# A change to a kernel

A Trainium2 kernel in Tile. Each change is traced through the code before it is run; then its result is given, and at the end why.

## The inputs

From the reference program:

~~~python
D_MODEL = 1024
BATCH = 1
SEQ = 256
DEPTH = 2
NORM_EPS = 1e-6
MASK_VALUE = -1e30
D_FF = 2816
N_BRANCHES = 4
BRANCH_WIDTH = 512
HG_HEADS = 4
HG_KDIM = 128
HG_VDIM = BRANCH_WIDTH // HG_HEADS
HG_CHUNK = 64
S5_GROUP = 16
S5_GROUPS = BRANCH_WIDTH // S5_GROUP
S5_STATE = 64
S5_DT_MIN = 1e-3
S5_DT_MAX = 1e-1
CONV_CH = BRANCH_WIDTH
CONV_WIDTH = 31
ATT_HEAD_DIM = 128
ATT_CONFIGS = ((128, 1), (512, 4), (2048, 16))
ATT_GROUPS = len(ATT_CONFIGS)
ATT_HEADS_PER_GROUP = BRANCH_WIDTH // ATT_HEAD_DIM
ATT_HEADS = ATT_GROUPS * ATT_HEADS_PER_GROUP
ATT_QBLOCK = 128
ROPE_THETA = 500000.0
ROPE_DIM = ATT_HEAD_DIM // 4
IN_SPLITS = (HG_HEADS * HG_KDIM, HG_HEADS * HG_KDIM, HG_HEADS * HG_VDIM, HG_HEADS * HG_VDIM,
             BRANCH_WIDTH, 2 * CONV_CH, 3 * ATT_HEADS * ATT_HEAD_DIM, N_BRANCHES * D_MODEL)
IN_WIDTH = int(sum(IN_SPLITS))
IN_SPLIT_POINTS = tuple(int(v) for v in np.cumsum(IN_SPLITS)[:-1])
kernel_name = 'hybrid_gated_parallel_mixers'
~~~

The reference program's inputs, by name, type and shape:

~~~text
x: float32 [1, 256, 1024]
positions: int32 [1, 256]
ffn1_norm: float32 [2, 1024]
ffn1_w_gate: float32 [2, 1024, 2816]
ffn1_w_up: float32 [2, 1024, 2816]
ffn1_w_down: float32 [2, 2816, 1024]
mix_norm: float32 [2, 1024]
w_in: float32 [2, 1024, 12288]
hg_lb_logits: float32 [2, 512]
hg_gnorm: float32 [2, 512]
s5_a_re: float32 [2, 32, 64]
s5_a_im: float32 [2, 32, 64]
s5_log_dt: float32 [2, 32]
s5_b_re: float32 [2, 32, 64, 16]
s5_b_im: float32 [2, 32, 64, 16]
s5_c_re: float32 [2, 32, 16, 64]
s5_c_im: float32 [2, 32, 16, 64]
s5_d: float32 [2, 512]
s5_w_glu: float32 [2, 512, 1024]
conv_w: float32 [2, 31, 512]
conv_b: float32 [2, 512]
conv_ln_g: float32 [2, 512]
conv_ln_b: float32 [2, 512]
w_branch: float32 [2, 4, 512, 1024]
w_out: float32 [2, 1024, 1024]
ffn2_norm: float32 [2, 1024]
ffn2_w_gate: float32 [2, 1024, 2816]
ffn2_w_up: float32 [2, 1024, 2816]
ffn2_w_down: float32 [2, 2816, 1024]
final_norm: float32 [1024]
~~~

## The kernel

This version passes the check below. Parts that the changes do not touch are left out, as marked.

~~~python
import math
from collections import deque
from contextlib import ExitStack
import numpy as np
import concourse.bass as bass
import concourse.tile as tile
from concourse import mybir
from concourse._compat import with_exitstack
from concourse.masks import make_identity
F32 = mybir.dt.float32
FR = mybir.dt.float32r
I32 = mybir.dt.int32
AF = mybir.ActivationFunctionType
ALU = mybir.AluOpType
AX = mybir.AxisListType
P = 128
DM = 1024
DFF = 2816
DEPTH = 2
EPS = 1e-6
NEG = -1e30
SC = 128.0 ** -0.5
W_COLS = 12288
C_Q, C_F, C_I, C_G, C_U, C_CA, C_CB, C_ATT, C_GATE = 0, 512, 1024, 1536, 2048, 2560, 3072, 3584, 8192
NW = 5
NRAW = 4
NHEAP = 23
LAG = 2.4
GO = -1
EARLY = 0.0
NHALF = 10
TWO_PI = 2.0 * math.pi
CW1 = 6.28125
CW2 = float(np.float32(TWO_PI - CW1) - np.float32(np.fmod(np.float32(TWO_PI - CW1), 2.0 ** -20)))
CW3 = TWO_PI - CW1 - CW2
MAGIC = 12582912.0
class Paced:
    def __init__(self, engine, cost):
        self.engine, self.cost, self.at = engine, cost, 0.0
    def __getattr__(self, name):
        f = getattr(self.engine, name)
        if name == "dma_start":
            return f
        def call(*args, **kw):
            self.at += self.cost(name, args)
            return f(*args, **kw)
        return call
def size(ap):
    return math.prod(ap.shape[1:])
def dve_cost(name, args):
    n = size(args[0])
    if name == "tensor_copy" or name == "tensor_scalar" and n > 64:
        return 0.08 + n / 1600
    return 0.1 + n / 960
def act_cost(name, args):
    return 0.1 + size(args[0]) / 1150
def pe_cost(name, args):
    if name == "transpose":
        return 0.11
    n = size(args[2])
    return max(0.107, n / 2370 * (1 if args[2].dtype == FR else 4))
class Stream:
    def __init__(self, nc, pool, groups, act, dve):
        self.nc, self.pool, self.act, self.dve = nc, pool, act, dve
        self.loads, self.slots = [], []
        for loads, slots in groups:
            base = len(self.loads)
            self.loads += loads
            self.slots += [(base + i, view) for i, view in slots]
        self.left = [0] * len(self.loads)
        for i, _ in self.slots:
            self.left[i] += 1
        self.raw = {}
        self.n_load = self.n_high = self.n_split = self.n_taken = self.n_done = 0
        self.ready = deque()
    def load(self):
        while self.n_load < len(self.loads) and len(self.raw) < NRAW:
            parts, k = self.loads[self.n_load]
            raw = self.pool.tile([P, 2048], F32, tag="raw", name=f"raw{self.n_load}", bufs=NRAW)
            raw = raw.rearrange("p (k f) -> p k f", k=k)
            for src, c0, n in parts:
                self.nc.sync.dma_start(raw[:, :, c0:c0 + n], src)
            self.raw[self.n_load] = raw
            self.n_load += 1
    def high(self):
        if self.n_high >= len(self.slots) or self.n_high - self.n_done > NW or self.n_high > self.n_split:
            return
        i, view = self.slots[self.n_high]
        src = view(self.raw[i])
        hi = self.pool.tile([P, 1024], FR, tag="whi", name=f"whi{self.n_high}", bufs=NW + 1)
        hv = hi.rearrange("p (k f) -> p k f", k=src.shape[1])
        self.act.activation(hv, src, AF.Copy)
        self.half = (i, src, hv)
        self.n_high += 1
    def pump(self, n=1):
        for _ in range(n):
            self.load()
            if self.n_high == self.n_split:
                self.high()
            if self.n_high == self.n_split or self.n_split - self.n_done >= NW:
                return
            i, src, hv = self.half
            lo = self.pool.tile([P, 1024], FR, tag="wlo", name=f"wlo{self.n_split}", bufs=NW)
            lv = lo.rearrange("p (k f) -> p k f", k=src.shape[1])
            self.dve.tensor_tensor(lv, src, hv.bitcast(F32), op=ALU.subtract)
            self.ready.append((hv, lv))
            self.n_split += 1
            self.left[i] -= 1
            if not self.left[i]:
                del self.raw[i]
            self.load()
            self.high()
    def take(self):
        while not self.ready:
            before = self.n_split
            self.pump()
            assert self.n_split > before
        self.n_taken += 1
        return self.ready.popleft()
    def done(self, n=1):
        self.n_done += n
        assert self.n_done <= self.n_taken
@with_exitstack
def trunk(ctx, tc, x_in, positions, ffn1_norm, ffn1_w_gate, ffn1_w_up, ffn1_w_down, mix_norm, w_in,
          hg_lb_logits, hg_gnorm, s5_a_re, s5_a_im, s5_log_dt, s5_b_re, s5_b_im, s5_c_re, s5_c_im,
          s5_d, s5_w_glu, conv_w, conv_b, conv_ln_g, conv_ln_b, w_branch, w_out, ffn2_norm,
          ffn2_w_gate, ffn2_w_up, ffn2_w_down, final_norm, out, dbg=None):
    nc = tc.nc
    V, S, T, G = Paced(nc.vector, dve_cost), Paced(nc.scalar, act_cost), Paced(nc.tensor, pe_cost), nc.gpsimd
    ctx.enter_context(tc.manual_schedule())
    sb = ctx.enter_context(tc.tile_pool(name="sb", bufs=1))
    ps = ctx.enter_context(tc.tile_pool(name="ps", bufs=1, space=bass.MemoryType.PSUM))
    dr = ctx.enter_context(tc.tile_pool(name="dr", bufs=1, space=bass.MemoryType.DRAM))
    def const(shape, name, dtype=F32):
        return sb.tile(shape, dtype, tag=name, name=name, bufs=1)
    def H(shape, name, dtype=F32):
        return sb.tile(shape, dtype, tag="heap", name=name, bufs=NHEAP)
    def H2(shape, name, dtype=F32):
        return sb.tile(shape, dtype, tag="half", name=name, bufs=NHALF)
    U8 = mybir.dt.uint8
    def acc_bank(name):
        return ps.tile([P, 512], F32, tag="acc", name=name, bufs=4)
    def tr_bank(name):
        return ps.tile([P, 512], F32, tag="mx", name=name, bufs=4)
    def mx_bank(name):
        return ps.tile([P, 512], F32, tag="mx", name=name, bufs=4)
    def tiny(shape, name, bufs=4):
        return sb.tile(shape, F32, tag=name, name=name, bufs=bufs)
    def split(hi, lo, src, eng_hi=None):
        S.activation(hi, src, AF.Copy)
        V.tensor_tensor(lo, src, hi.bitcast(F32), op=ALU.subtract)
    groups = []
    def rows_of(w, r0, n, c0, w_):
        return w[r0:r0 + n, c0:c0 + w_].rearrange("(k p) f -> p k f", p=P)
    def g_tok(w, pieces):
        loads = []
        for i in range(2):
            parts, at = [], 0
            for c0, n in pieces:
                parts.append((rows_of(w, 512 * i, 512, c0, n), at, n))
                at += n
            loads.append((parts, 4))
        groups.append((loads, [(i, lambda r, j=j: r[:, 2 * j:2 * j + 2, :]) for i in range(2) for j in range(2)]))
    def g_feat(w, c0, n=512):
        if n == 512:
            loads = [([(rows_of(w, 512 * i, 512, c0, 512), 0, 512)], 4) for i in range(2)]
            groups.append((loads, [(i, lambda r, j=j: r[:, :, 256 * j:256 * j + 256])
                                   for j in range(2) for i in range(2)]))
        else:
            loads = [([(rows_of(w, 0, 1024, c0, 256), 0, 256)], 8)]
            groups.append((loads, [(0, lambda r, j=j: r[:, 4 * j:4 * j + 4, :]) for j in range(2)]))
    def g_rows_feat(w, order):
        for h in range(2):
# ... lines 174 to 176 left out
            i = 0
            while i < 4:
                j = i + 1
                while j < 4 and cols[j] == cols[j - 1] + 1:
                    j += 1
                parts.append((rows_of(w, 0, 512, P * cols[i], P * (j - i)), P * i, P * (j - i)))
                i = j
            groups.append(([(parts, 4)], [(0, lambda r, j=j: r[:, :, 256 * j:256 * j + 256]) for j in range(2)]))
    def g_rows(w):
        for i in range(w.shape[0] // 256):
            groups.append(([([(rows_of(w, 256 * i, 256, 0, 1024), 0, 1024)], 2)],
                           [(0, lambda r, j=j: r[:, j:j + 1, :]) for j in range(2)]))
    FFC = [(i * 512, 512) for i in range(5)] + [(2560, 256)]
    def g_ffn(wg, wu, wd):
        for c0, n in FFC:
            for w in (wg, wu):
                if c0 == 0:
                    g_tok(w, [(0, 512)])
                else:
                    g_feat(w, c0, n)
        g_rows(wd)
    GLU_ORDER = [(i, 4 + i) for i in range(4)]
    BR_ORDER = [(2 * i, 2 * i + 1) for i in range(4)]
    PIECES = [(k, h, g) for h in range(4) for k in range(3) for g in range(3)]
    def att_runs(i):
        return [(C_ATT + 1536 * k + 512 * g + P * h, P) for k, h, g in PIECES[4 * i:4 * i + 4]]
    ORDER = [("i",), ("u",), ("f",), ("q",), ("g",)] + [("att", i) for i in range(9)] + [("b",), ("a",)] + \
        [("gate", 0), ("branch", 0), ("gate", 1), ("glu",), ("branch", 1), ("gate", 3), ("branch", 3),
         ("gate", 2), ("branch", 2)]
    SIMPLE = {"i": C_I, "u": C_U, "b": C_CB, "a": C_CA, "q": C_Q, "f": C_F, "g": C_G}
    for l in range(DEPTH):
        g_ffn(ffn1_w_gate[l], ffn1_w_up[l], ffn1_w_down[l])
        for what, *arg in ORDER:
            if what in "ig":
                g_tok(w_in[l], [(SIMPLE[what], 512)])
            elif what in SIMPLE:
                g_feat(w_in[l], SIMPLE[what])
            elif what == "att":
                g_tok(w_in[l], att_runs(arg[0]))
            elif what == "gate":
                for half in range(2):
                    g_feat(w_in[l], C_GATE + 1024 * arg[0] + 512 * half)
            elif what == "glu":
                g_rows_feat(s5_w_glu[l], GLU_ORDER)
            else:
                g_rows_feat(w_branch[l, arg[0]], BR_ORDER)
        for half in range(2):
            g_tok(w_out[l], [(512 * half, 512)])
        g_ffn(ffn2_w_gate[l], ffn2_w_up[l], ffn2_w_down[l])
    ws = Stream(nc, sb, groups, S, V)
    side = []
    def start(gen, late=0):
        job = [late, gen, False, 0]
        side.append(job)
        side.sort(key=lambda j: j[0])
        return job
    def step(job):
        at = [e.at for e in (V, S)]
        try:
            ticks = next(job[1]) or 0
        except StopIteration:
            side.remove(job)
            return False
        job[2] = ticks == GO
        if not job[2]:
            job[3] = max([e.at + 0.25 for e, a in zip((V, S), at) if e.at > a] + [T.at + 2.6 * ticks]) - EARLY
        return True
    def room():
        return V.at - T.at < LAG and S.at - T.at < LAG
    def finish(job):
        while job in side:
            for j in list(side):
                step(j)
    free = [3]
    def grab(n=1):
        while free[0] < n:
            yield
        free[0] -= n
    def drop(n=1):
        free[0] += n
    def tick(quiet=False):
        ws.pump()
        V.at, S.at = max(V.at, T.at), max(S.at, T.at)
        for job in list(side):
            if quiet or not room():
                return
            if job[2] or job[3] <= T.at:
                while step(job) and job[2] and room():
                    pass
    ident = const([P, P], "ident")
    make_identity(nc, ident)
    x = [const([P, DM], f"x{t}") for t in range(2)]
    for t in range(2):
        nc.scalar.dma_start(x[t], x_in[0, t * P:(t + 1) * P, :])
    gain_src = []
    for l in range(DEPTH):
        gain_src += [ffn1_norm[l], mix_norm[l], ffn2_norm[l]]
    gain_src.append(final_norm)
    gains = {}
    def load_gain(n):
        if n < len(gain_src) and n not in gains:
            g = H([P, DM], f"gain{n}")
            src = gain_src[n]
            nc.scalar.dma_start(g, bass.AP(tensor=src.tensor, offset=src.offset, ap=[[0, P], [1, DM]]))
            gains[n] = g
    load_gain(0)
    ws.load()
    neghalf = const([P, 1], "neghalf")
    G.memset(neghalf, -0.5)
    halfpi = const([P, 1], "halfpi")
    G.memset(halfpi, math.pi / 2)
    NV = 32
    rows = H2([P, P], "rows")
    r0 = 0
    col = {}
    for key, src in (("lb", hg_lb_logits), ("cb", conv_b), ("lg", conv_ln_g), ("lbn", conv_ln_b)):
        nc.scalar.dma_start(rows[r0:r0 + 8, :], src.rearrange("l (b p) -> (l b) p", p=P))
        col[key] = r0
        r0 += 8
    rows5 = H2([96, P], "rows5")
    nc.scalar.dma_start(rows5[0:32, :], s5_a_re.rearrange("l (j g) p -> (l j) (g p)", g=2))
    nc.scalar.dma_start(rows5[32:64, :], s5_a_im.rearrange("l (j g) p -> (l j) (g p)", g=2))
    ldt2 = const([96, 2], "ldt2")
    nc.scalar.dma_start(ldt2[64:96, :], s5_log_dt.rearrange("l (j g) -> (l j) g", g=2))
    rowsw = [H2([124, P], f"rowsw{l}") for l in range(DEPTH)]
    for l in range(DEPTH):
        nc.scalar.dma_start(rowsw[l], conv_w[l].rearrange("w (b p) -> (w b) p", p=P))
    posr = H2([2, P], "posr", I32)
    nc.scalar.dma_start(posr, positions.rearrange("o (b p) -> (o b) p", p=P))
    vcol = const([P, NV], "vcol")
    cw = [const([P, 31, 4], f"cw{l}") for l in range(DEPTH)]
    s5p = const([P, 96], "s5p")
    lbc = const([P, 4], "lbc")
    omlb = const([P, 4], "omlb")
    omlbs = const([P, 4], "omlbs")
    cosd = const([P, 2, 32], "cosd")
    sind = const([P, 2, 32], "sind")
    amask = const([P, 3, 256], "amask")
    hmask = const([P, 7, 64], "hmask", mybir.dt.uint8)
    def range_reduce(dst, src, tag):
        k = H2(list(src.shape), "rr_k" + tag)
        V.tensor_scalar(k, src, 1.0 / TWO_PI, None, op0=ALU.mult)
        V.tensor_scalar(k, k, MAGIC, None, op0=ALU.add)
        V.tensor_scalar(k, k, MAGIC, None, op0=ALU.subtract)
        V.scalar_tensor_tensor(dst, k, -CW1, src, op0=ALU.mult, op1=ALU.add)
        V.scalar_tensor_tensor(dst, k, -CW2, dst, op0=ALU.mult, op1=ALU.add)
        V.scalar_tensor_tensor(dst, k, -CW3, dst, op0=ALU.mult, op1=ALU.add)
        V.tensor_scalar(dst, dst, math.pi, -math.pi, op0=ALU.min, op1=ALU.max)
    s5v = {}
    def prepare():
        dd = H([P, 3, 256], "dd", I32)
        di = H([P, 3, 256], "di", I32)
        lev = H2([P, 4, P], "lev", I32)
        G.iota(dd[:, 0, :], pattern=[[-1, 256]], base=P, channel_multiplier=1)
        yield
        V.tensor_scalar(di[:, 1, :], dd[:, 0, :], 3, None, op0=ALU.bitwise_and)
        V.tensor_scalar(di[:, 2, :], dd[:, 0, :], 15, None, op0=ALU.bitwise_and)
        neg = H2([P, 256], "neg")
        V.tensor_scalar(neg, dd[:, 0, :], 0.0, NEG, op0=ALU.is_lt, op1=ALU.mult)
        for g in range(3):
            if g == 0:
                V.tensor_scalar(amask[:, g, :], dd[:, 0, :], 128.0, NEG, op0=ALU.is_gt, op1=ALU.mult)
            else:
                V.tensor_scalar(amask[:, g, :], di[:, g, :], 0.0, NEG, op0=ALU.not_equal, op1=ALU.mult)
            V.tensor_tensor(amask[:, g, :], amask[:, g, :], neg, op=ALU.min)
# ... lines 342 to 351 left out
        b = mx_bank("prep0")
        T.transpose(b[:, :NV], rows[:NV, :], ident[:NV, :NV])
        V.tensor_copy(vcol, b[:, :NV])
        yield
        for l in range(DEPTH):
            b = mx_bank(f"prepw{l}")
            T.transpose(b[:, :124], rowsw[l], ident[:124, :124])
            V.tensor_copy(cw[l].rearrange("p w b -> p (w b)"), b[:, :124])
            yield
        V.tensor_copy(rows5[64:96, :].rearrange("r (g p) -> r g p", g=2),
                      ldt2[64:96, :, None].to_broadcast([32, 2, 64]))
        yield
        b = mx_bank("prep5")
        T.transpose(b[:, :96], rows5, ident[:96, :96])
        V.tensor_copy(s5p, b[:, :96])
        posf = H2([2, P], "posf")
        V.tensor_copy(posf, posr)
        yield
        b = mx_bank("preppos")
        T.transpose(b[:, :2], posf, ident[:2, :2])
        pcol = tiny([P, 2], "pcol", 1)
        V.tensor_copy(pcol, b[:, :2])
        inv = np.float32(500000.0) ** (-np.arange(16, dtype=np.float32) / np.float32(16))
# ... lines 375 to 381 left out
        red = H2([P, 2, 16], "red")
        src = H2([P, 2, 16], "angc")
        V.tensor_copy(src, ang[:, :, 0, :])
        range_reduce(red, src, "rope")
        yield
        S.activation(sind[:, :, 16:32], red, AF.Sin)
# ... lines 388 to 391 left out
        yield
        e = tiny([P, 4, 4], "lbe", 1)
        l0, l1 = vcol[:, col["lb"]:col["lb"] + 4], vcol[:, col["lb"] + 4:col["lb"] + 8]
        V.tensor_tensor(e[:, 0], l0, l1, op=ALU.max)
        V.tensor_tensor(e[:, 1], l0, e[:, 0], op=ALU.subtract)
# ... lines 397 to 407 left out
        def t5(name):
            if name in ("mag", "cth", "sth", "zr", "zi"):
                return const([P, 32], "s5" + name)
            return t5t[:, t5n.setdefault(name, len(t5n)), :]
        are, aim, ldt = s5p[:, 0:32], s5p[:, 32:64], s5p[:, 64:96]
        dt, xr, mag, th, thr = t5("dt"), t5("xr"), t5("mag"), t5("th"), t5("thr")
        S.activation(dt, ldt, AF.Exp)
        V.tensor_tensor(xr, are, dt, op=ALU.mult)
# ... lines 416 to 420 left out
        S.activation(hs, thr, AF.Sin, scale=0.5)
        V.scalar_tensor_tensor(ab, thr, -1.0, thr, op0=ALU.mult, op1=ALU.max)
        S.activation(hc, ab, AF.Sin, bias=halfpi, scale=-0.5)
# ... lines 424 to 429 left out
        S.activation(th2, xr, AF.Tanh, scale=0.5)
# ... lines 431 to 443 left out
        V.tensor_tensor(t1, are, are, op=ALU.mult)
# ... lines 445 to 447 left out
        V.tensor_tensor(t1, m1, are, op=ALU.mult)
# ... lines 449 to 451 left out
        V.tensor_tensor(t1, abim, are, op=ALU.mult)
# ... lines 453 to 462 left out
    def s5_tables(l):
# ... lines 464 to 530 left out
        T.transpose(b[:, 0:16], dx.rearrange("h a i c -> h (a i c)"), ident[:16, :16])
        dcol = tiny([P, 16], "dcol", 1)
        V.tensor_copy(dcol, b[:, 0:16])
        ct = H2([P, 2, 16, 16], "ct")
        for k in range(2):
            b = mx_bank(f"s5c{k}")
            for a in range(4):
                for g in range(2):
                    T.matmul(b[64 * g:64 * g + 64, a * P:(a + 1) * P], craw[:, k, a, :], ident, start=True, stop=True)
            bv = b.rearrange("p (j g c) -> p j g c", g=2, c=16)
            for g in range(2):
                S.activation(ct[64 * g:64 * g + 64, k], bv[64 * g:64 * g + 64, :, g, :], AF.Copy)
            yield
        for half in range(2):
# ... lines 545 to 548 left out
            for k in range(2):
# ... lines 550 to 552 left out
                if k == 0:
                    V.tensor_tensor(C4[0][:, hs], u1, u2, op=ALU.subtract)
                else:
                    V.scalar_tensor_tensor(C4[1][:, hs], u1, -1.0, u2, op0=ALU.mult, op1=ALU.subtract)
                yield GO
        kb = [mx_bank(f"s5k{g}") for g in range(2)]
        for quarter in range(4):
            half, h0 = quarter // 2, 4 * (quarter % 2)
            hs = slice(4 * quarter, 4 * quarter + 4)
            CA = H2([P, 2, 4, 4, 16], "CA")
            BA = H2([P, 2, 4, 4, 16], "BA")
# ... lines 564 to 577 left out
        for g in range(2):
            bv = kb[g].rearrange("p (h s c) -> p s h c", h=8, s=4)
            for i in range(4):
                for i0 in range(i + 1):
                    if i0 == 0:
                        V.tensor_scalar(K4v[:, g, i], bv[:, i], mi[:, 0:1], None, op0=ALU.mult)
                    else:
                        V.scalar_tensor_tensor(K4v[:, g, i], bv[:, i - i0], mi[:, i0:i0 + 1], K4v[:, g, i],
                                               op0=ALU.mult, op1=ALU.add)
# ... lines 587 to 593 left out
        yield GO
        e = [tiny([P, 2, 16], f"s5e{i}", 1) for i in range(2)]
        V.tensor_copy(e[0][:, 0], cth)
        V.tensor_copy(e[0][:, 1], sth)
        i = 0
        def square(i):
            c_, s_, d = e[i][:, 0], e[i][:, 1], e[1 - i]
            V.tensor_tensor(tt[:, 0], c_, c_, op=ALU.mult)
            V.tensor_tensor(tt[:, 1], s_, s_, op=ALU.mult)
            V.tensor_tensor(d[:, 0], tt[:, 0], tt[:, 1], op=ALU.subtract)
            V.scalar_tensor_tensor(d[:, 1], c_, 2.0, s_, op0=ALU.mult, op1=ALU.mult)
            return 1 - i
# ... lines 606 to 609 left out
        n = 1
        while n < 64:
            cb, sb_ = (e[i][:, k, :, None].to_broadcast([P, 16, n]) for k in range(2))
            for k, op in ((0, ALU.subtract), (1, ALU.add)):
                u1, u2 = H2([P, 16, 32], "u1"), H2([P, 16, 32], "u2")
                V.tensor_tensor(u1[:, :, :n], ctab[:, :, :n], (cb, sb_)[k], op=ALU.mult)
                V.tensor_tensor(u2[:, :, :n], stab[:, :, :n], (sb_, cb)[k], op=ALU.mult)
                V.tensor_tensor((ctab, stab)[k][:, :, n:2 * n], u1[:, :, :n], u2[:, :, :n], op=op)
                if n > 4:
                    yield GO
            n *= 2
            if n < 64:
                i = square(i)
            yield GO
    def mm3(o, ah, al, bh, bl, first, last):
        T.matmul(o, ah, bh, start=first, stop=False)
        T.matmul(o, ah, bl, start=False, stop=False)
        T.matmul(o, al, bh, start=False, stop=last)
    def cols_tok(hT, evac, name, outer=False, between=None, before_last=None):
        banks = [acc_bank(f"{name}_t{t}") for t in range(2)]
        slots = []
        def part(t, s):
            hi, lo = slots[s]
            for k in range(2):
                kk = 2 * s + k
                hh, hl = hT[0][kk // 4], hT[1][kk // 4]
                tc_ = slice(t * P, (t + 1) * P)
                mm3(banks[t], hh[:, kk % 4, tc_], hl[:, kk % 4, tc_], hi[:, k, :], lo[:, k, :], kk == 0, kk == 7)
        if outer:
            for t in range(2):
                for s in range(4):
                    if t == 0:
                        slots.append(ws.take())
                    if t == 1 and s == 3 and before_last:
                        before_last()
                    part(t, s)
                    if t == 1:
                        ws.done()
                    if s == 1:
                        tick(True)
                evac(t, banks[t])
                tick(True)
                if t == 0 and between:
                    between()
        else:
            for s in range(4):
                slots.append(ws.take())
                for t in range(2):
                    part(t, s)
                    if s == 3:
                        if t == 1:
                            ws.done()
                        evac(t, banks[t])
                if s < 3:
                    ws.done()
                tick()
    def cols_feat(hT, evac, name, n=512):
        for half in range(n // 256):
            slots = [ws.take() for _ in range(2)]
            bank = acc_bank(f"{name}_h{half}")
            for fb in range(2):
                fs = slice(fb * P, (fb + 1) * P)
                for kk in range(8):
                    hi, lo = slots[kk // 4]
                    mm3(bank[:, fb * 256:(fb + 1) * 256], hi[:, kk % 4, fs], lo[:, kk % 4, fs],
                        hT[0][kk // 4][:, kk % 4, :], hT[1][kk // 4][:, kk % 4, :], kk == 0, kk == 7)
                if fb == 0:
                    tick()
            ws.done(2)
            evac(half, bank)
            tick()
    def rows_feat(yT, evac, name, slots=(0, 1, 2, 3)):
        for i in range(4):
            bank = acc_bank(f"{name}_{i}")
            hi, lo = ws.take()
            for fb in range(2):
                fs = slice(fb * P, (fb + 1) * P)
                for k in range(4):
                    mm3(bank[:, fb * 256:(fb + 1) * 256], hi[:, k, fs], lo[:, k, fs],
                        yT[0][:, slots[k], :], yT[1][:, slots[k], :], k == 0, k == 3)
            ws.done()
            evac(i, bank)
            tick()
    norm_no = [0]
    def norm_stats(t):
        ss = tiny([P, 2], "ss")
        junk = H2([P, 512], "junk")
        for n in range(2):
            S.activation(junk, x[t][:, n * 512:(n + 1) * 512], AF.Square, scale=1.0 / 32.0, accum_out=ss[:, n:n + 1])
        var = tiny([P, 2], "var")
        V.scalar_tensor_tensor(var[:, 0:1], ss[:, 0:1], EPS, ss[:, 1:2], op0=ALU.add, op1=ALU.add)
        G.tensor_tensor(var[:, 1:2], var[:, 0:1], neghalf, op=ALU.pow)
        return var[:, 1:2]
    def norm_rows(t, rstd, n):
        xn = H([P, DM], f"xn{n}_{t}")
        for b in range(2):
            bs = slice(512 * b, 512 * b + 512)
            V.scalar_tensor_tensor(xn[:, bs], x[t][:, bs], rstd, gains[n][:, bs], op0=ALU.mult, op1=ALU.mult)
        return xn
    def norm_turn(t, xn, n, hT):
        for b in range(2):
            bank = tr_bank(f"xT{n}_{t}{b}")
            for i in range(4):
                f = 4 * b + i
                T.transpose(bank[:, i * P:(i + 1) * P], xn[:, f * P:(f + 1) * P], ident)
            bv = bank.rearrange("p (k f) -> p k f", k=4)
            split(hT[0][b][:, :, t * P:(t + 1) * P], hT[1][b][:, :, t * P:(t + 1) * P], bv)
    class Norm:
        def __init__(self, final=False):
            self.n, self.final = norm_no[0], final
            norm_no[0] += 1
            self.xn = {}
            if not final:
                self.hT = ([H([P, 4, 256], f"hTh{self.n}_{b}", FR) for b in range(2)],
                           [H([P, 4, 256], f"hTl{self.n}_{b}", FR) for b in range(2)])
        def rows(self, t):
            rstd = norm_stats(t)
            self.xn[t] = norm_rows(t, rstd, self.n)
            if self.final:
                nc.sync.dma_start(out[0, t * P:(t + 1) * P, :], self.xn[t])
            if t == 1:
                del gains[self.n]
        def turn(self, t):
            if t in self.xn and not self.final:
                norm_turn(t, self.xn.pop(t), self.n, self.hT)
    def ffn(norm, tail):
        hT = norm.hT
        gT = ([], [])
        waiting = deque()
        for c, (c0, n) in enumerate(FFC):
            gh = H([P, 4, 256], f"gh{c}", FR) if n == 512 else H2([P, 2, 256], f"gh{c}", FR)
            gl = H([P, 4, 256], f"gl{c}", FR) if n == 512 else H2([P, 2, 256], f"gl{c}", FR)
            gT[0].append(gh)
            gT[1].append(gl)
            sg = {}
            if c == 0:
                def ev_gate(t, bank):
                    sg[t] = H2([P, 512], f"sg{t}")
                    S.activation(sg[t], bank, AF.Silu)
                def ev_up(t, bank, gh=gh, gl=gl, sg=sg):
                    V.tensor_tensor(sg[t], bank, sg[t], op=ALU.mult)
                    g = sg[t]
                    def turn():
                        yield
                        b = tr_bank(f"gT{t}")
                        for i in range(4):
                            T.transpose(b[:, i * P:(i + 1) * P], g[:, i * P:(i + 1) * P], ident)
                        split(gh[:, :, t * P:(t + 1) * P], gl[:, :, t * P:(t + 1) * P],
                              b.rearrange("p (k f) -> p k f", k=4))
                    start(turn())
                cols_tok(hT, ev_gate, "gate0", outer=True, between=lambda: norm.turn(1))
                cols_tok(hT, ev_up, "up0")
            else:
                def ev_gate(h, bank):
                    sg[h] = H2([P, 512], f"sg{h}")
                    S.activation(sg[h], bank, AF.Silu)
                def ev_up(h, bank, gh=gh, gl=gl):
                    V.tensor_tensor(sg[h], bank, sg[h], op=ALU.mult)
                    split(gh[:, 2 * h:2 * h + 2, :], gl[:, 2 * h:2 * h + 2, :],
                          sg[h].rearrange("p (k f) -> p k f", k=2))
                cols_feat(hT, ev_gate, f"gate{c}", n)
                cols_feat(hT, ev_up, f"up{c}", n)
        acc = [[acc_bank(f"down{t}{n}") for n in range(2)] for t in range(2)]
        NK, TAIL = 22, 5
        late = []
        def down(t, k, slot):
            hi, lo = slot
            gh, gl = gT[0][k // 4], gT[1][k // 4]
            tc_ = slice(t * P, (t + 1) * P)
            for n in range(2):
                ns = slice(n * 512, (n + 1) * 512)
                mm3(acc[t][n], gh[:, k % 4, tc_], gl[:, k % 4, tc_], hi[:, 0, ns], lo[:, 0, ns], k == 0, k == NK - 1)
        for k in range(NK - TAIL):
            slot = ws.take()
            down(0, k, slot)
            down(1, k, slot)
            ws.done()
            tick()
        for t in range(2):
            for i, k in enumerate(range(NK - TAIL, NK)):
                if t == 0:
                    late.append(ws.take())
                elif i == TAIL - 1:
                    tail.norm.turn(0)
                down(t, k, late[i])
                if t == 1:
                    ws.done()
                    tick(True)
            tail.rows(t, acc[t], 0.5)
    class Tail:
        def __init__(self, final=False):
            self.norm, self.final = None, final
        def rows(self, t, acc, scale):
            if t == 0:
                self.norm = Norm(self.final)
                load_gain(self.norm.n)
            for i in range(2):
                V.scalar_tensor_tensor(x[t][:, i * 512:(i + 1) * 512], acc[i], scale, x[t][:, i * 512:(i + 1) * 512],
                                       op0=ALU.mult, op1=ALU.add)
            self.norm.rows(t)
    def mixers(l, norm, tail):
        hT = norm.hT
        yT = {}
        m = {}
        gnb = H2([P, 512], "gnb")
        gsrc = hg_gnorm[l]
        nc.scalar.dma_start(gnb, bass.AP(tensor=gsrc.tensor, offset=gsrc.offset, ap=[[0, P], [1, 512]]))
        def pair(name):
            return H([P, 4, 256], name + "h", FR), H([P, 4, 256], name + "l", FR)
        def hgrn():
            qT, kT, Pm = m["qT"], m["kT"], m["lf"]
            while "s5" not in m:
                yield
            K = H([P, 4, 256], "KL")
# ... lines 824 to 826 left out
            def halves(a, mm):
                return a.rearrange("p h t -> p (h t)").rearrange("p (n s m) -> p n s m", s=2, m=mm)
            ERs, ELs = {}, {}
            def decays(lev):
# ... lines 831 to 838 left out
                if lev >= 6:
                    for i in range(nb):
                        S.activation(EL[:, i, :], Pv[:, i, 0, :], AF.Exp, bias=Pv[:, i, 0, mm - 1:mm], scale=-1.0)
                elif lev > 0:
                    V.tensor_tensor(EL, tot, Pv[:, :, 0, :], op=ALU.subtract)
                    S.activation(EL, EL, AF.Exp)
                if lev < 7:
                    V.tensor_tensor(Pv[:, :, 1, :], Pv[:, :, 1, :], tot, op=ALU.add)
            def factors(lev):
                kv, qv, Kv = (halves(a, 1 << lev) for a in (kT, qT, K))
                V.tensor_tensor(ERs[lev], ERs[lev], qv[:, :, 1, :], op=ALU.mult)
                if lev > 0:
                    V.tensor_tensor(Kv[:, :, 0, :], ELs.pop(lev), kv[:, :, 0, :], op=ALU.mult)
            yield
            for half in range(2):
                yield from grab()
                b = mx_bank(f"hd{half}")
                for p4 in range(4):
                    p8 = 4 * half + p4
                    h, blk = p8 // 2, p8 % 2
                    T.matmul(b[:, p4 * P:(p4 + 1) * P], kT[:, h, blk * P:(blk + 1) * P],
                             qT[:, h, blk * P:(blk + 1) * P], start=True, stop=True)
                if half == 0:
                    decays(0)
                else:
                    factors(0)
                yield
# ... lines 866 to 868 left out
            for lev in range(8):
# ... lines 870 to 873 left out
                if lev < 7:
                    for p8 in range(8):
                        h, blk = p8 // 2, p8 % 2
                        T.matmul(b[:, p8 * 64:(p8 + 1) * 64], K[:, h, blk * P:(blk + 1) * P],
                                 ERf[:, p8 * 64:(p8 + 1) * 64], start=True, stop=True)
                    decays(lev + 1)
                else:
                    for h in range(4):
                        T.matmul(b[:, h * P:(h + 1) * P], K[:, h, 0:P], ERf[:, h * P:(h + 1) * P],
                                 start=True, stop=True)
                yield
                if lev < 7:
# ... lines 886 to 890 left out
                    factors(lev + 1)
                else:
                    ax = H2([P, 4, P], "attx")
                    S.activation(ax, b.rearrange("p (h t) -> p h t", h=4), AF.Copy)
                drop()
                yield
            while "sg" not in m:
                yield
            v, sgn = m.pop("v"), m.pop("sg")
            yT[0] = pair("yA")
            for t in range(2):
                yield from grab()
                b = mx_bank(f"ho{t}")
                for h in range(4):
                    hs = slice(h * P, (h + 1) * P)
                    T.matmul(b[:, hs], at[:, 2 * h + t, :], v[:, t, hs], start=True, stop=(t == 0))
                    if t:
                        T.matmul(b[:, hs], ax[:, h, :], v[:, 0, hs], start=False, stop=True)
# ... lines 909 to 929 left out
        def s5():
            ctab, stab, B4, C4, K4 = tab.pop(l)
            ud = dr.tile([P, 4, 256], F32, tag=f"ud{l}", name=f"ud{l}", bufs=1)
            nc.scalar.dma_start(ud, m.pop("uT"))
            yield 4
            U = H([P, 16, 64], "U")
# ... lines 936 to 959 left out
            W = [H([P, 16, 64], f"W{k}") for k in range(2)]
# ... lines 961 to 985 left out
            X = [H([P, 16, 64], "X0"), W[0]]
# ... lines 987 to 1017 left out
            zd = dr.tile([P, 16, 64], F32, tag=f"zd{l}", name=f"zd{l}", bufs=1)
# ... lines 1019 to 1078 left out
        def rope_turn(raw, pieces, name):
# ... lines 1080 to 1082 left out
            A = tiny([P, 2, 4, 32], "ropeA", 1)[:, :, :n]
            B = tiny([P, 2, 4, 32], "ropeB", 1)[:, :, :n]
# ... lines 1085 to 1126 left out
        def attend(h):
# ... lines 1128 to 1132 left out
            for qb in range(2):
# ... lines 1134 to 1170 left out
                def pv(i0, part, pT):
                    for i, (g, kb) in enumerate(part):
                        T.matmul(bo[:, 0:P], pT[:, i, :], v[:, kb, g * P:(g + 1) * P],
                                 start=(i0 + i == 0), stop=(i0 + i == len(blocks) - 1))
                for i0 in range(0, len(blocks), 3):
                    part = blocks[i0:i0 + 3]
                    b = tr_bank("pTb")
# ... lines 1178 to 1196 left out
        def ev_i(t, bank):
            if t == 0:
                m["v"] = H([P, 2, 512], "hv")
            S.activation(m["v"][:, t, :], bank, AF.Copy)
        def two(bank):
            return bank.rearrange("p (k f) -> p k f", k=2)
        def ev_u(h, bank):
            if h == 0:
                m["uT"] = H([P, 4, 256], "uT")
            S.activation(m["uT"][:, 2 * h:2 * h + 2, :].rearrange("p k (i n) -> p k n i", i=4),
                         bank.rearrange("p (k n i) -> p k n i", k=2, i=4), AF.Copy)
        def ev_q(h, bank):
            if h == 0:
                m["qT"] = H([P, 4, 256], "qT")
            S.activation(m["qT"][:, 2 * h:2 * h + 2, :], two(bank), AF.Silu)
        def ev_g(t, bank):
            if t == 0:
                m["sg"] = H([P, 2, 512], "hsg")
            S.activation(m["sg"][:, t, :], bank, AF.Silu)
            V.tensor_tensor(m["sg"][:, t, :], m["sg"][:, t, :], gnb, op=ALU.mult)
        def ev_b(h, bank):
            m["sb", h] = H2([P, 512], f"cvb{h}")
            S.activation(m["sb", h], bank, AF.Sigmoid)
        def ev_a(h, bank):
            if h == 0:
                m["z"] = H([P, 4, 256], "cz")
            V.tensor_tensor(m["z"][:, 2 * h:2 * h + 2, :], two(bank), two(m["sb", h]), op=ALU.mult)
        def ev_f(h, bank):
# ... lines 1225 to 1231 left out
            if l == 0:
                V.tensor_scalar(kT[:, hs, :], kT[:, hs, :], SC, None, op0=ALU.mult)
            else:
                for i in (2 * h, 2 * h + 1):
                    S.activation(kT[:, i, :], kT[:, i, :], AF.Copy, scale=omlbs[:, i:i + 1])
# ... lines 1237 to 1241 left out
        def attend_all(h, before):
            while before in side:
                yield
            yield from attend(h)
        merged = mT = None
        gt = None
        for what, *arg in ORDER:
            if what in "ig":
                cols_tok(hT, ev[what], "p" + what, outer=(what == "i"), between=lambda: norm.turn(1))
            elif what in SIMPLE:
                cols_feat(hT, ev[what], "p" + what)
                if what == "u":
                    gens[1] = start(s5())
                elif what == "q":
                    gens[0] = start(hgrn(), 2)
                elif what == "a":
                    gens[2] = start(conv(), 3)
            elif what == "att":
                ci = arg[0]
                cols_tok(hT, ev_att(ci), f"att{ci}")
                for h in range(4):
                    if (9 * h + 8) // 4 == ci:
                        gens[3] = start(attend_all(h, gens.get(3)), 1)
            elif what == "gate":
                gt = [H([P, 4, 256], f"gate{arg[0]}_{i}") for i in range(2)]
                for half in range(2):
                    def ev_gt(h, bank):
                        S.activation(gt[half][:, 2 * h:2 * h + 2, :], two(bank), AF.Sigmoid)
                    cols_feat(hT, ev_gt, f"pgt{arg[0]}{half}")
            elif what == "glu":
                finish(gens[1])
                yT[1] = pair("yB")
                def ev_glu(i, bank):
                    sgm, ym = H2([P, 256], "glus"), H2([P, 256], "glum")
                    S.activation(sgm, bank[:, 256:512], AF.Sigmoid)
                    V.tensor_tensor(ym.rearrange("p (n i) -> p i n", i=4), bank[:, 0:256].rearrange("p (i n) -> p i n", i=4),
                                    sgm.rearrange("p (i n) -> p i n", i=4), op=ALU.mult)
                    split(yT[1][0][:, i, :], yT[1][1][:, i, :], ym)
                rows_feat(m.pop("zT"), ev_glu, "glu", slots=(0, 2, 1, 3))
            else:
                b = arg[0]
                finish(gens[b])
                first, last = merged is None, b == 2
                if first:
                    merged = [H([P, 4, 256], f"mrg{i}") for i in range(2)]
                if last:
                    mT = ([H([P, 4, 256], f"mTh{i}", FR) for i in range(2)],
                          [H([P, 4, 256], f"mTl{i}", FR) for i in range(2)])
                def ev_br(i, bank):
                    cs = slice(2 * (i % 2), 2 * (i % 2) + 2)
                    dst, gv = merged[i // 2][:, cs, :], gt[i // 2][:, cs, :]
                    if first:
                        V.tensor_tensor(dst, two(bank), gv, op=ALU.mult)
                    else:
                        V.tensor_tensor(gv, two(bank), gv, op=ALU.mult)
                        V.tensor_tensor(dst, dst, gv, op=ALU.add)
                    if last:
                        split(mT[0][i // 2][:, cs, :], mT[1][i // 2][:, cs, :], dst)
                rows_feat(yT.pop(b), ev_br, f"br{b}")
        hold = {}
        for half in range(2):
            def ev_o(t, bank):
                hold[t, half] = bank
                if half == 1:
                    tail.rows(t, [hold[t, 0], hold[t, 1]], 1.0)
            cols_tok(mT, ev_o, f"po{half}", outer=(half == 1), before_last=lambda: tail.norm.turn(0))
    ws.pump(NW)
    norm = Norm()
    for t in range(2):
        norm.rows(t)
        if t == 0:
            norm.turn(t)
    g_prep = start(prepare())
    for l in range(DEPTH):
        def tables(l=l):
            while g_prep in side:
                yield
            yield from s5_tables(l)
        g_tab = start(tables())
        for i, phase in enumerate((ffn, mixers, ffn)):
            tail = Tail(final=(l == DEPTH - 1 and i == 2))
            if phase is mixers:
                finish(g_prep)
                finish(g_tab)
                mixers(l, norm, tail)
            else:
                ffn(norm, tail)
            norm = tail.norm
_INS = ['x', 'positions', 'ffn1_norm', 'ffn1_w_gate', 'ffn1_w_up', 'ffn1_w_down', 'mix_norm', 'w_in',
        'hg_lb_logits', 'hg_gnorm', 's5_a_re', 's5_a_im', 's5_log_dt', 's5_b_re', 's5_b_im', 's5_c_re',
        's5_c_im', 's5_d', 's5_w_glu', 'conv_w', 'conv_b', 'conv_ln_g', 'conv_ln_b', 'w_branch', 'w_out',
        'ffn2_norm', 'ffn2_w_gate', 'ffn2_w_up', 'ffn2_w_down', 'final_norm']
_OUTS = [((1, 256, 1024), 'float32')]
def kernel(**inputs):
    import numpy as _np
    import concourse.bacc as _bacc
    import concourse.tile as _tile
    from concourse import mybir as _mybir
    from concourse.bass_utils import run_bass_kernel_spmd as _run
    nc = _bacc.Bacc("TRN2", target_bir_lowering=False, num_devices=1)
    arrays, args = {}, []
    for name in _INS:
        a = _np.ascontiguousarray(inputs[name])
        arrays[f"in_{name}_dram"] = a
        args.append(nc.dram_tensor(f"in_{name}_dram", a.shape, _mybir.dt.from_np(a.dtype), kind="ExternalInput").ap())
    for i, (shape, dtype) in enumerate(_OUTS):
        dt = _mybir.dt.from_np(_np.dtype(dtype))
        args.append(nc.dram_tensor(f"out_{i}_dram", shape, dt, kind="ExternalOutput").ap())
    with _tile.TileContext(nc) as tc:
        trunk(tc, *args)
    r = _run(nc, [arrays], core_ids=[0])
    got = tuple(r.results[0][f"out_{i}_dram"] for i in range(len(_OUTS)))
    return got[0]
~~~

## The check

Each version is built for the chip and then run in the instruction-level simulator with its race detector on. The run must end, and the outputs must be finite and agree with the reference within bounds. A version can fail by a data race, a semaphore race, a deadlock, NaN or inf, wrong values, a read of memory that it has not written, or a refusal by the build. The simulator fills memory that was never written with NaN and refuses most reads of bytes that still belong to an earlier tile. Tile gives a tile its slot at its first write; tiles of one tag take their slots in the order in which the code first writes them, while other ready work may be reordered; a deadlock over slots is found when the kernel is built.

## Change 1, to the kernel above

~~~diff
--- before.py
+++ after.py
@@ -26,6 +26,7 @@
 NRAW = 4
 NHEAP = 23
 LAG = 2.4
+TAIL = 5
 GO = -1
 EARLY = 0.0
 NHALF = 10
@@ -73,8 +74,8 @@
         self.raw = {}
         self.n_load = self.n_high = self.n_split = self.n_taken = self.n_done = 0
         self.ready = deque()
-    def load(self):
-        while self.n_load < len(self.loads) and len(self.raw) < NRAW:
+    def load(self, most=NRAW):
+        while self.n_load < len(self.loads) and len(self.raw) < most:
             parts, k = self.loads[self.n_load]
             raw = self.pool.tile([P, 2048], F32, tag="raw", name=f"raw{self.n_load}", bufs=NRAW)
             raw = raw.rearrange("p (k f) -> p k f", k=k)
@@ -266,8 +267,7 @@
     ident = const([P, P], "ident")
     make_identity(nc, ident)
     x = [const([P, DM], f"x{t}") for t in range(2)]
-    for t in range(2):
-        nc.scalar.dma_start(x[t], x_in[0, t * P:(t + 1) * P, :])
+    nc.sync.dma_start(x[0], x_in[0, 0:P, :])
     gain_src = []
     for l in range(DEPTH):
         gain_src += [ffn1_norm[l], mix_norm[l], ffn2_norm[l]]
@@ -277,9 +277,11 @@
         if n < len(gain_src) and n not in gains:
             g = H([P, DM], f"gain{n}")
             src = gain_src[n]
-            nc.scalar.dma_start(g, bass.AP(tensor=src.tensor, offset=src.offset, ap=[[0, P], [1, DM]]))
+            (nc.scalar if n else nc.sync).dma_start(g, bass.AP(tensor=src.tensor, offset=src.offset, ap=[[0, P], [1, DM]]))
             gains[n] = g
     load_gain(0)
+    ws.load(1)
+    nc.sync.dma_start(x[1], x_in[0, P:2 * P, :])
     ws.load()
     neghalf = const([P, 1], "neghalf")
     G.memset(neghalf, -0.5)
@@ -289,20 +291,22 @@
     rows = H2([P, P], "rows")
     r0 = 0
     col = {}
-    for key, src in (("lb", hg_lb_logits), ("cb", conv_b), ("lg", conv_ln_g), ("lbn", conv_ln_b)):
-        nc.scalar.dma_start(rows[r0:r0 + 8, :], src.rearrange("l (b p) -> (l b) p", p=P))
+    for key in ("lb", "cb", "lg", "lbn"):
         col[key] = r0
         r0 += 8
     rows5 = H2([96, P], "rows5")
-    nc.scalar.dma_start(rows5[0:32, :], s5_a_re.rearrange("l (j g) p -> (l j) (g p)", g=2))
-    nc.scalar.dma_start(rows5[32:64, :], s5_a_im.rearrange("l (j g) p -> (l j) (g p)", g=2))
     ldt2 = const([96, 2], "ldt2")
-    nc.scalar.dma_start(ldt2[64:96, :], s5_log_dt.rearrange("l (j g) -> (l j) g", g=2))
     rowsw = [H2([124, P], f"rowsw{l}") for l in range(DEPTH)]
-    for l in range(DEPTH):
-        nc.scalar.dma_start(rowsw[l], conv_w[l].rearrange("w (b p) -> (w b) p", p=P))
     posr = H2([2, P], "posr", I32)
-    nc.scalar.dma_start(posr, positions.rearrange("o (b p) -> (o b) p", p=P))
+    def load_rows():
+        for key, src in (("lb", hg_lb_logits), ("cb", conv_b), ("lg", conv_ln_g), ("lbn", conv_ln_b)):
+            nc.scalar.dma_start(rows[col[key]:col[key] + 8, :], src.rearrange("l (b p) -> (l b) p", p=P))
+        nc.scalar.dma_start(rows5[0:32, :], s5_a_re.rearrange("l (j g) p -> (l j) (g p)", g=2))
+        nc.scalar.dma_start(rows5[32:64, :], s5_a_im.rearrange("l (j g) p -> (l j) (g p)", g=2))
+        nc.scalar.dma_start(ldt2[64:96, :], s5_log_dt.rearrange("l (j g) -> (l j) g", g=2))
+        for l in range(DEPTH):
+            nc.scalar.dma_start(rowsw[l], conv_w[l].rearrange("w (b p) -> (w b) p", p=P))
+        nc.scalar.dma_start(posr, positions.rearrange("o (b p) -> (o b) p", p=P))
     vcol = const([P, NV], "vcol")
     cw = [const([P, 31, 4], f"cw{l}") for l in range(DEPTH)]
     s5p = const([P, 96], "s5p")
@@ -645,10 +649,12 @@
                     part(t, s)
                     if t == 1:
                         ws.done()
-                    if s == 1:
+                        tick(True)
+                    elif s == 1:
                         tick(True)
                 evac(t, banks[t])
-                tick(True)
+                if t == 0:
+                    tick(True)
                 if t == 0 and between:
                     between()
         else:
@@ -770,7 +776,7 @@
                 cols_feat(hT, ev_gate, f"gate{c}", n)
                 cols_feat(hT, ev_up, f"up{c}", n)
         acc = [[acc_bank(f"down{t}{n}") for n in range(2)] for t in range(2)]
-        NK, TAIL = 22, 5
+        NK = 22
         late = []
         def down(t, k, slot):
             hi, lo = slot
@@ -1305,12 +1311,14 @@
                 if half == 1:
                     tail.rows(t, [hold[t, 0], hold[t, 1]], 1.0)
             cols_tok(mT, ev_o, f"po{half}", outer=(half == 1), before_last=lambda: tail.norm.turn(0))
-    ws.pump(NW)
+    S.activation(tiny([P, 1], "warm", 1), neghalf, AF.Silu)
     norm = Norm()
-    for t in range(2):
-        norm.rows(t)
-        if t == 0:
-            norm.turn(t)
+    norm.rows(0)
+    norm.turn(0)
+    ws.pump(2)
+    norm.rows(1)
+    ws.pump(2)
+    load_rows()
     g_prep = start(prepare())
     for l in range(DEPTH):
         def tables(l=l):
~~~

### Trace

1. The hunks, in order.
   - `TAIL = 5` becomes a module name, and `ffn` keeps only `NK = 22`.
   - `Stream.load` gains `most=NRAW`. Tag `raw`, 4 slots.
   - `x[0]` and `gain0` now load on the sync queue. Then come `ws.load(1)`, `x[1]` on sync, and `ws.load()`.
   - The small-parameter DMAs into `rows`, `rows5`, `ldt2`, `rowsw` and `posr` move into `load_rows()`. Tag `half` (10 slots) and a const.
   - `cols_tok(outer=True)` ticks after every `ws.done()` of t=1, and no longer ticks after the t=1 `evac`.
   - The prologue drops `ws.pump(NW)`. It adds a `warm` Silu (new tag `warm`), then `rows(0)`, `turn(0)`, `pump(2)`, `rows(1)`, `pump(2)`, `load_rows()`.

2. Names. Does `TAIL` still resolve inside `ffn`? The uses are `range(NK - TAIL)`, `range(NK - TAIL, NK)` and `i == TAIL - 1`. The local assignment is gone, so all three read the module value 5. The parameter `tail` and class `Tail` are different names. The loops give k=0..16 and then 17..21, as before.

3. `load(1)`. At the first call `raw` is empty and `n_load` is 0. `len(self.raw) < 1` holds, so raw0 is written and the length becomes 1; the loop stops. `ws.load()` then adds raw1, raw2 and raw3, giving 4 tiles in 4 slots. No reader has been traced yet and no slot is reused, so nothing on sync waits. The queue order is x0, gain0, raw0, x1, raw1..3. Issue order proves no completion, but each reader depends on its own tile's write, and Tile supplies that wait.

4. Sources and writers. `(nc.scalar if n else nc.sync).dma_start(g, ...)` parses as engine selection and then a call; n=0 takes sync. Its partition-step-0 AP is the source, where repeats are allowed. The write of x[1] precedes `norm.rows(1)` in code. `del gains[self.n]` runs only at t=1, after both `norm_rows` calls used `gains[0]`.

5. Moved rows. Who reads `rows`, `rows5`, `rowsw`, `ldt2` or `posr` before `load_rows()`? The printed readers are inside `prepare()`, a generator. `start(prepare())` only stores it, and it comes after `load_rows()`. Its first step comes from a non-quiet `tick`, inside `ffn`. `rows` gets 8 rows at 0, 8, 16 and 24, exactly the `rows[:NV]` that is read. `rows5[64:96]` is written from `ldt2` by VectorE before its transpose. `rowsw` is written whole, 124 rows, and so is `posr`. `col` is filled with 0, 8, 16, 24 before the function is called. Every byte read there has a writer.

6. Slots of `half`. The tiles are created early but first written late. Could that cross with `junk`? First-write order is now junk(0), junk(1), rows, rows5, rowsw0, rowsw1, posr. A slot comes at first write, not at `tile()`. Even with both junks held, this is 7 of 10. The junks' only accessors are the two Square activations of each, already ahead on ScalarE. From `prepare` on, the same five parameter tiles are live as before, so the peak there is unchanged.

7. The warm instruction. `S.activation(tiny([P, 1], "warm", 1), neghalf, AF.Silu)` reads `neghalf`, memset on GpSimd earlier in code. Output and input are SBUF [128,1] fp32, legal on ScalarE. The output is never read, which blocks no later tile because tag `warm` is used once. `act_cost` sees size 1.

8. Space, in bytes per partition. heap 23×4096=94208; half 10×2048=20480; raw 4×8192=32768; whi 6×4096=24576; wlo 5×4096=20480; x 8192. These sum to 200704, against about 212992 usable (the Trainium skill's SBUF page gives about 208 KiB after descriptor scratch). Printed constants: ident 512, cw 992, s5p 384, vcol 128, lbc/omlb/omlbs 48, cosd+sind 512, amask 3072, hmask 448, five s5 vectors 640, ropeA/B 2048. That is 8784, for 209488, leaving 3504. The small tiles printed take several hundred more. Some allocations are in lines left out, so the full total cannot be formed. `warm` adds 4 bytes, or a few tens if padded. An overflow would need the unseen remainder to leave less than that.

9. Prologue stream. After `rows(0)` and `turn(0)`, `pump(2)` starts with n_high=n_split=n_done=0. Trip 1: `high()` writes whi0 and wlo0 follows; n_split=1, and then `high()` writes whi1. Trip 2: wlo1 is written, n_split=2, and whi2 is written. The next `pump(2)` makes n_split=4, n_high=5. That is 5 of 6 whi slots and 4 of 5 wlo. Load 0 has two views, so raw0 is deleted at n_split=2. `load()` then traces raw4, which waits on the readers of raw0, already traced. ScalarE waiting for raw0 depends only on the sync queue, which does not depend on ScalarE for its first four raws. No cycle exists.

10. First matmuls. gate0 with t=0 takes slots 0..3, all ready. `tick(True)` at s=1 pumps to n_split=5, n_high=6: `n_high - n_done` was 5, not above NW, so `high()` was allowed, filling whi to 6 slots. The tick after `evac(0)` returns on 5-0>=5. `between()` then runs `norm.turn(1)`; `xn[1]` exists. hT columns 128..255 are thus written before the t=1 parts read them.

11. The new t=1 ticks. s=0: `part(1,0)`, then `ws.done()` (n_done=1), then `tick(True)`. wlo5 reuses slot 0, whose last matmuls are traced already; `high()` then writes whi6 into whi0's slot. s=1, 2 and 3 repeat this with n_done=2, 3 and 4, and n_split reaches 9. Is a slot overwritten before its last read? No: Tile holds the slot until its tile's last read, and `done` always follows `part`, so that read is already traced. n_done never passes n_taken=4. The `elif s == 1` still serves t=0.

12. The dropped tick after `evac(1)`. Can the next `take` starve? After step 11, n_split=9 and n_taken=4, so five slots are ready. Where the deque is empty, `take` pumps itself; its assertion needs n_split-n_done<5, and an outer pass holds at most 3 undone slots when taking another. This closes. For `po1`, `before_last` comes before part(1,3), and `norm.xn[0]` came from `tail.rows(0)` at the t=0 evac. The s=3 tick now precedes `evac(1)`. It touches only stream tiles and cost counters, while the two held acc banks and the next norm's tiles are untouched.

13. Pacing. A quiet tick returns before stepping any job, but it raises `V.at`/`S.at`. Later side jobs may shift by a step, changing heap and mx interleaving. Printed mx users in `hgrn` go through `grab()` with three credits against four banks, and `finish` still forces order before consumers. `attend`, `conv` and part of `hgrn` are left out, so heap peaks cannot be counted. The shift is confined to three outer calls per layer pattern, and no printed line turns it into a cycle.

14. Weighing. Every moved read has its write earlier in code, slot counts stay within 4, 5, 6 and 10, and arithmetic values are unchanged. The riskiest new access is the whi/wlo reuse by the extra t=1 ticks, closed by `ws.done()` standing after `part(t, s)`. The residual risk is a slot cycle from altered pacing, or a nearly full SBUF. The forecast is a pass.

Verdict before the run: it passes the check (chance of passing: 88 in 100).

### Result

The version passed the check.

## Why change 1 passed

A near version deadlocked:

~~~text
DeadlockException: Deadlock detected!
Tile raw5_85 (needed by I-86, InstDMACopy from kernel.py::83) is waiting for a slot of tag 'raw' of pool 'sb' (bufs=4); all of that tag's slots are held by raw1_77, raw2_79, raw3_81, raw4_83.
If the tiles on a line above must be live at the same time, raise bufs= for their tag or give some of them another tag.
  line 1358, in kernel: with _tile.TileContext(nc) as tc:
~~~

From that version to this one:

~~~diff
--- before.py
+++ after.py
@@ -75,6 +75,6 @@
         self.n_load = self.n_high = self.n_split = self.n_taken = self.n_done = 0
         self.ready = deque()
-    def load(self, n=NRAW):
-        while self.n_load < len(self.loads) and len(self.raw) < n:
+    def load(self, most=NRAW):
+        while self.n_load < len(self.loads) and len(self.raw) < most:
             parts, k = self.loads[self.n_load]
             raw = self.pool.tile([P, 2048], F32, tag="raw", name=f"raw{self.n_load}", bufs=NRAW)
~~~

The easiest place to break was the bound in `load`. Its body runs `for src, c0, n in parts:`, which rebinds `n` to a column width. This version calls the bound `most`, so `len(self.raw) < most` keeps its meaning: `ws.load(1)` writes raw0 and stops, x[1] follows on sync, and `ws.load()` stops at four tiles.

In the near version the parameter was `n`. The first trip compares against 1; then `n` is 512, and `ws.load(1)` runs far past four tiles. All those DMAs precede x[1]'s on sync. The first `ws.pump(2)` traces both pairs of reads of raw0, so raw4 gets its slot. raw5 needs raw1's slot, but raw1's remaining reads stand in the second `ws.pump(2)`, behind `norm.rows(1)`, which needs x[1], which is queued behind raw5. The message names raw5 waiting with raw1 to raw4 holding the slots; the part of the cycle through x[1] is likely, read from the code.

The rule, from the code: a refill of `raw` is safe when the outgoing tile's reads are already traced and nothing those reads wait for stands behind it on sync. Here `del self.raw[i]` after the last view, together with the intact bound, ensures that. The kernel before the change compared with `NRAW` directly, so the inner `n` was harmless there.

The trace in hindsight. Step 3 decided it: it ran `ws.load(1)` to one tile and kept x[1] ahead of raw1 to raw3. Step 9 followed raw0's release to raw4 correctly. Neither noticed that the inner loop rebinds `n`, or that the name `most` is what keeps the bound.

Step 13 is false in "three outer calls per layer": there are four, gate0 in each of two `ffn` calls, the `i` projection, and `po1`.

Steps 8 and 13 left open the SBUF total and the slot peaks in left-out `attend`, `conv` and part of `hgrn`. The result settles both for this build and simulation. A chip run is not run.

To carry over. When a loop bound becomes a parameter, check that no inner loop rebinds its name, and check which DMAs on the same queue would stand behind an over-long prefetch.
